# A change to a kernel

A Trainium2 kernel in raw Bass. Each change is traced through the code before it is run; then its result is given, and at the end why.

## The inputs

From the reference program:

~~~python
D_MODEL = 1024
BATCH = 1
SEQ = 256
DEPTH = 1
DEC_BATCH = 1
DEC_SEQ = 2048
PAST_LEN = 256
GRID_W = 64
GLA_HEADS = 4
GLA_DK = 64
GLA_DV = 128
GLA_LOWRANK = 16
GLA_GATE_NORM = 16.0
GLA_CHUNK = 64
ATT_HEADS = 8
ATT_KV_HEADS = 2
HEAD_DIM = 64
ROPE_AXIS_DIM = HEAD_DIM // 2
ROPE_THETA = 10000.0
Q_BLOCK = 128
D_FF = -(-8 * D_MODEL // (3 * 256)) * 256
N_MOD = 6
EPS = 1e-6
SPLIT_SIZES = (GLA_HEADS * GLA_DK, GLA_HEADS * GLA_DK, GLA_HEADS * GLA_DV, GLA_HEADS * GLA_DV,
               2 * GLA_LOWRANK, ATT_HEADS * HEAD_DIM, ATT_KV_HEADS * HEAD_DIM, ATT_KV_HEADS * HEAD_DIM)
D_IN_PROJ = sum(SPLIT_SIZES)
D_MIX = GLA_HEADS * GLA_DV + ATT_HEADS * HEAD_DIM
kernel_name = 'hybrid_gla_gqa_prefix_dit_step'
F32 = jnp.float32
_drawn_inputs = setup_inputs
def setup_inputs(seed: int = 0) -> dict:
    key = jax.random.key(seed)
    ks = jax.random.split(key, 24)
    nrm = jax.random.normal
    D = D_MODEL
    return {
        'x_prompt': nrm(ks[0], (BATCH, SEQ, D), F32),
        'x_sample': nrm(ks[1], (DEC_BATCH, DEC_SEQ, D), F32),
        'cache_k': nrm(ks[2], (DEC_BATCH, DEPTH, PAST_LEN, ATT_KV_HEADS, HEAD_DIM), F32),
        'cache_v': nrm(ks[3], (DEC_BATCH, DEPTH, PAST_LEN, ATT_KV_HEADS, HEAD_DIM), F32),
        'state_gla_fwd': nrm(ks[4], (DEC_BATCH, DEPTH, GLA_HEADS, GLA_DK, GLA_DV), F32),
        'state_gla_bwd': nrm(ks[5], (DEC_BATCH, DEPTH, GLA_HEADS, GLA_DK, GLA_DV), F32),
        'c': nrm(ks[6], (DEC_BATCH, D), F32),
        'c_ctx': nrm(ks[7], (D,), F32),
        'ada_w': nrm(ks[8], (DEPTH, D, N_MOD * D), F32) * D ** -0.5,
        'ada_b': nrm(ks[9], (DEPTH, N_MOD * D), F32) * 0.02,
        'norm1_g': 1.0 + 0.02 * nrm(ks[10], (DEPTH, D), F32),
        'norm2_g': 1.0 + 0.02 * nrm(ks[11], (DEPTH, D), F32),
        'w_in': nrm(ks[12], (DEPTH, D, D_IN_PROJ), F32) * D ** -0.5,
        'w_gk2': nrm(ks[13], (DEPTH, 2, GLA_LOWRANK, GLA_HEADS * GLA_DK), F32) * GLA_LOWRANK ** -0.5,
        'b_gk2': nrm(ks[14], (DEPTH, 2, GLA_HEADS * GLA_DK), F32) * 0.1,
        'gla_norm_g': 1.0 + 0.02 * nrm(ks[15], (DEPTH, GLA_DV), F32),
        'q_norm_g': 1.0 + 0.02 * nrm(ks[16], (DEPTH, HEAD_DIM), F32),
        'k_norm_g': 1.0 + 0.02 * nrm(ks[17], (DEPTH, HEAD_DIM), F32),
        'w_out': nrm(ks[18], (DEPTH, D_MIX, D), F32) * D_MIX ** -0.5,
        'w_ffn1': nrm(ks[19], (DEPTH, D, D_FF), F32) * D ** -0.5,
        'w_ffn3': nrm(ks[20], (DEPTH, D, D_FF), F32) * D ** -0.5,
        'w_ffn2': nrm(ks[21], (DEPTH, D_FF, D), F32) * D_FF ** -0.5,
        'final_g': 1.0 + 0.02 * nrm(ks[22], (D,), F32),
    }
def setup_inputs(seed=0):
    import zlib
    import numpy as np
    out = dict(_drawn_inputs(seed))
    spreads = {}
    factors = {'cache_k': 8.0,
     'cache_v': 8.0,
     'state_gla_fwd': 42.384,
     'state_gla_bwd': 41.289,
     'norm1_g': 3.301,
     'norm2_g': 12.319,
     'gla_norm_g': 7.974,
     'q_norm_g': 8.0,
     'k_norm_g': 8.142,
     'final_g': 7.956}
    for name, (base, spread) in spreads.items():
        noise = np.random.default_rng([zlib.crc32(name.encode()), seed]).standard_normal(out[name].shape)
        drawn = base * np.exp(spread * noise) if base else spread * noise
        out[name] = __import__('jax').numpy.asarray(drawn.astype(out[name].dtype))
    for name, factor in factors.items():
        out[name] = (out[name] * factor).astype(out[name].dtype)
    return out
~~~

## The kernel

This version passes the check below. Parts that the changes do not touch are left out, as marked.

~~~python
from contextlib import ExitStack
import numpy as np
import concourse.bass as bass
from concourse import mybir
F32 = mybir.dt.float32
F32R = mybir.dt.float32r
U32 = mybir.dt.uint32
ALU = mybir.AluOpType
ACT = mybir.ActivationFunctionType
AX = mybir.AxisListType
P = 128
D_MODEL = 1024
KC = D_MODEL // P
T_LAT = 2048
T_CTX = 256
PAST = 256
N_LAT = T_LAT // P
N_CTX = T_CTX // P
NT = N_LAT + N_CTX
GH = 4
DK = 64
DV = 128
LR = 16
AH = 8
KVH = 2
HD = 64
# ... lines 27 to 31 left out
CH = 64
# ... lines 33 to 37 left out
def wait(eng, sem, value):
    if not (isinstance(value, int) and value <= 0):
        eng.wait_ge(sem, value)
# ... lines 41 to 59 left out
def bc(ap, axis, n):
    a = ap.unsqueeze(axis)
    shape = list(a.shape)
    shape[axis] = n
    return a.to_broadcast(shape)
class Names:
    pass
class Phase:
# ... lines 68 to 72 left out
    def semaphores(self, names):
        new = [self.nc.alloc_semaphore(name=f"{self.name}_{n}") for n in names.split()]
        self.handles += new
        return new
# ... lines 77 to 79 left out
    def sb(self, name, shape, dt=F32):
        return self.stack.enter_context(self.nc.sbuf_tensor(f"{self.name}_{name}", shape, dt))
    def ps(self, name, cols=512):
        return self.stack.enter_context(self.nc.psum_tensor(f"{self.name}_{name}", [P, cols], F32))
def modulation(nc, g):
    NCH = N_MOD * D_MODEL // 512
    with ExitStack() as stack:
        ph = Phase(nc, stack, "mod")
        s = ph.s
        (s.rows, s.w0, s.w1, s.silu, s.tr, s.cT, s.acc, s.bias, s.out, s.back, s.mtr, s.mT, s.done) = ph.semaphores(
# ... lines 90 to 104 left out
        with nc.Block() as block:
            @block.sync
            def _(sp):
                sp.dma_start(g.ident[:, :], g.d_ident).then_inc(s.rows, 16)
                sp.dma_start(crow[0:KC, :], g.c.rearrange("a (k p) -> (a k) p", p=P)).then_inc(s.rows, 16)
                sp.dma_start(crow[KC:2 * KC, :], g.c_ctx.rearrange("(k p) -> k p", p=P)).then_inc(s.rows, 16)
                sp.dma_start(nrow[0:KC, :], g.norm1_g.rearrange("l (k p) -> (l k) p", p=P)).then_inc(s.rows, 16)
                sp.dma_start(nrow[KC:2 * KC, :], g.norm2_g.rearrange("l (k p) -> (l k) p", p=P)).then_inc(s.rows, 16)
                for r in range(2):
                    sp.dma_start(adab[r:r + 1, :], g.ada_b).then_inc(s.rows, 16)
                for n in range(2):
                    sp.dma_start(aw[:, n], ada_w[:, :, n * 512:(n + 1) * 512]).then_inc(s.w[n], 16)
                with sp.Fori(1, NCH // 2) as i:
                    for par in range(2):
                        sp.wait_ge(s.acc, i * 2 + (par - 1))
# ... lines 120 to 125 left out
            def _(act):
                act.wait_ge(s.rows, 16 * 7)
                act.activation(srow[:, :], crow[:, :], ACT.Silu).then_inc(s.silu, 1)
            @block.tensor
            def _(pe):
                pe.wait_ge(s.silu, 1)
                pe.transpose(p_tr[:, 0:2 * KC], srow[:, :], g.ident[0:2 * KC, 0:2 * KC])
                pe.transpose(p_tr[:, 2 * KC:4 * KC], nrow[:, :], g.ident[0:2 * KC, 0:2 * KC]).then_inc(s.tr, 1)
                pe.wait_ge(s.cT, 1)
                def chunk(n, half, par):
# ... lines 136 to 139 left out
                    last.then_inc(s.acc, 1)
# ... lines 141 to 146 left out
                pe.transpose(p_tr[:, 64:64 + 2 * N_MOD * KC], modr[:, :], g.ident[0:96, 0:96]).then_inc(s.mtr, 1)
            @block.vector
            def _(dve):
# ... lines 150 to 153 left out
                with dve.Fori(0, NCH // 2) as i:
                    for par in range(2):
                        dve.wait_ge(s.acc, i * 2 + (par + 1))
                        cols = bass.ds(i * 1024 + par * 512, 512)
                        dve.tensor_tensor(mod[:, cols], p_acc[par][0:2, :], adab[:, cols], ALU.add).then_inc(s.bias, 1)
# ... lines 159 to 166 left out
                last.then_inc(s.done, 1)
                dve.wait_ge(s.done, 1)
class Front:
    def __init__(self, ph, s, g, norm, used):
        self.s, self.g, self.norm, self.used = s, g, norm, used
        (s.x0, s.x1, s.sq, s.ms, s.rstd, s.xn, s.tr, s.hT, s.hi, s.split) = ph.semaphores("x0 x1 sq ms rstd xn tr hT hi split")
# ... lines 173 to 178 left out
        self.hi = ph.sb("hi", [P, 2, KC, P], F32R)
        self.lo = ph.sb("lo", [P, 2, KC, P], F32R)
# ... lines 181 to 191 left out
    def normalise(self, dve, T):
        t, half, par = T
        dve.wait_ge(self.s.sq, t + 1)
        dve.tensor_scalar(self.ms[:, par, :], self.ss[:, par, :], 1.0 / D_MODEL, EPS, ALU.mult, ALU.add).then_inc(self.s.ms, 1)
        dve.wait_ge(self.s.rstd, t + 1)
        dve.tensor_scalar(self.x[:, par, :], self.x[:, par, :], self.rstd[:, par, :], None, ALU.mult).then_inc(self.s.xn, 1)
# ... lines 198 to 201 left out
    def transpose(self, pe, T):
        t, half, par = T
        pe.wait_ge(self.s.xn, t + 1)
        wait(pe, self.s.hT, t)
        for k in range(KC):
            last = pe.transpose(self.p_tr[:, k * P:(k + 1) * P], self.x[:, par, k * P:(k + 1) * P], self.g.ident[:, :])
        last.then_inc(self.s.tr, 1)
# ... lines 209 to 217 left out
    def split(self, dve, T):
# ... lines 219 to 221 left out
        dve.tensor_copy(self.hi[:, par], self.hT[:, :, :]).then_inc(self.s.hi, 1)
        dve.wait_ge(self.s.hi, t + 1)
        dve.tensor_tensor(self.lo[:, par], self.hT[:, :, :], self.hi[:, par].bitcast(F32), ALU.subtract).then_inc(self.s.split, 1)
def load_split_weights(ph, s, w_dram, n_k, cols, w_hi, w_lo, stage):
    (s.w0, s.w1, s.w_hi, s.w_lo) = ph.semaphores("w0 w1 w_hi w_lo")
# ... lines 227 to 230 left out
    def act_part(act):
        for k in range(n_k):
            act.wait_ge([s.w0, s.w1][k % 2], 16 * (k // 2 + 1))
            act.activation(w_hi[:, k, :], stage[:, k % 2, 0:cols], ACT.Copy).then_inc(s.w_hi, 1)
# ... lines 235 to 247 left out
def attention_projection(nc, g):
    NH = AH + KVH
    with ExitStack() as stack:
        ph = Phase(nc, stack, "qkv")
        s = ph.s
        (s.gain, s.gmul, s.rope0, s.rope1, s.mq, s.mkv, s.eq, s.ekv, s.psq, s.ssh, s.msh, s.rsh, s.cs, s.qn, s.m1, s.m2,
         s.rot, s.hq, s.lo_q, s.hk, s.lo_k, s.vhi, s.vlo, s.ptr, s.eptr, s.eptk, s.qout0, s.qout1, s.cache) = ph.semaphores(
# ... lines 255 to 282 left out
        with nc.Block() as block:
            @block.sync
            def _(sp):
# ... lines 286 to 313 left out
                sp.wait_ge(s.cache, 16 * 2 * N_CTX)
            @block.scalar
            def _(act):
                w_act(act)
                def step(U):
# ... lines 319 to 322 left out
                    if T := U.at(3):
# ... lines 324 to 326 left out
                        act.activation(qkv[:, par, 0:NQ], p_q[par][:, :], ACT.Copy).then_inc(s.eq, 1)
                        act.wait_ge(s.mkv, t + 1)
                        act.activation(qkv[:, par, NQ:D_ATT], p_kv[:, 0:D_ATT - NQ], ACT.Copy).then_inc(s.ekv, 1)
# ... lines 330 to 333 left out
                    if T := U.at(4):
# ... lines 335 to 340 left out
                        act.activation(qT[:, par], p_t[:, 0:AH * P].rearrange("p (h q) -> p h q", h=AH), ACT.Copy).then_inc(s.eptr, 1)
                        kt = key_tile(t)
                        col = kt * P
                        act.activation(g.keysT[:, :, :, bass.ds(col, P)],
                                       p_t[:, AH * P:(AH + 4) * P].rearrange("p (g a q) -> p g a q", g=KVH, a=2), ACT.Copy).then_inc(s.eptk, 1)
# ... lines 346 to 348 left out
            def _(dve):
# ... lines 350 to 356 left out
                def step(U):
# ... lines 358 to 361 left out
                    if T := U.at(3):
                        t, hf, par = T
                        dve.wait_ge(s.psq, t + 1)
                        dve.tensor_reduce(ssh[:, :], psq[:, :].rearrange("p (h d) -> p h d", d=HD), AX.X, ALU.add).then_inc(s.ssh, 1)
                        dve.wait_ge(s.ssh, t + 1)
                        dve.tensor_scalar(msh[:, :], ssh[:, :], 1.0 / HD, EPS, ALU.mult, ALU.add).then_inc(s.msh, 1)
# ... lines 368 to 373 left out
                        dve.tensor_tensor(qn[:, :, :], qkv[:, par, 0:NH * HD].rearrange("p (h d) -> p h d", d=HD),
                                          bc(rsh[:, :], 2, HD), ALU.mult).then_inc(s.qn, 1)
# ... lines 376 to 379 left out
                        dve.tensor_tensor(m1[:, :, :], qn[:, :, :], cs[:, 0], ALU.mult).then_inc(s.m1, 1)
                        dve.wait_ge(s.m1, t + 1)
                        dve.wait_ge(s.m2, t + 1)
                        dve.tensor_tensor(rot[:, par], m1[:, :, :], m2[:, :, :], ALU.add).then_inc(s.rot, 1)
# ... lines 384 to 386 left out
                        dve.tensor_copy(khl[:, :, 0:2, :], bc(rot[:, par, AH:NH, :], 2, 2)).then_inc(s.hk, 1)
# ... lines 388 to 393 left out
            def _(pool):
                pool.wait_ge(s.gmul, 1)
                def step(U):
                    if T := U.at(0):
                        fr.root(pool, T)
                    if T := U.at(3):
# ... lines 400 to 404 left out
                        pool.tensor_tensor(cs[:, 1], gain[:, 1], bc(rope[:, par, 1, :], 1, NH), ALU.mult).then_inc(s.cs, 1)
# ... lines 406 to 416 left out
            def _(pe):
                pe.wait_ge(s.w_lo, KC)
                def step(U):
                    if T := U.at(1):
                        fr.transpose(pe, T)
                    if T := U.at(2):
# ... lines 423 to 425 left out
                        for k in range(KC):
                            last = split_product(pe, p_q[par][:, :], ((fr.hi[:, par, k], fr.lo[:, par, k]),
                                                 (w_hi[:, k, 0:NQ], w_lo[:, k, 0:NQ])), k == 0, k == KC - 1)
                        last.then_inc(s.mq, 1)
                        wait(pe, s.ekv, t)
                        for k in range(KC):
                            last = split_product(pe, p_kv[:, 0:D_ATT - NQ], ((fr.hi[:, par, k], fr.lo[:, par, k]),
                                                 (w_hi[:, k, NQ:D_ATT], w_lo[:, k, NQ:D_ATT])), k == 0, k == KC - 1)
                        last.then_inc(s.mkv, 1)
                    if T := U.at(3):
                        t, hf, par = T
                        pe.wait_ge(s.lo_q, t + 1)
                        pe.wait_ge(s.lo_k, t + 1)
                        wait(pe, s.eptr, t)
                        wait(pe, s.eptk, t)
                        for h in range(AH):
                            pe.transpose(p_t[:, h * P:(h + 1) * P], qhl[:, h].rearrange("p a d -> p (a d)").bitcast(F32), g.ident[:, :])
                        for n in range(4):
                            last = pe.transpose(p_t[:, (AH + n) * P:(AH + n + 1) * P],
                                                khl[:, n // 2, 2 * (n % 2):2 * (n % 2) + 2, :].rearrange("p a d -> p (a d)").bitcast(F32),
                                                g.ident[:, :])
                        last.then_inc(s.ptr, 1)
                steps(pe, 4, step)
def attention(nc, g):
    G4 = AH // KVH
    NKT = (T_LAT + PAST) // P
    NKC = T_CTX // P
    NS = NKT // 2
    ROW = 4 * P
# ... lines 455 to 469 stand in the diff
        ckp = ph.sb("ckp", [P, 2, KVH, 4, HD], F32R)
        qa = ph.sb("qa", [P, 2, ROW], F32R)
        qb = ph.sb("qb", [P, 2, ROW], F32R)
        mx = ph.sb("mx", [P, 2, G4, FULL + 1])
        wm = ph.sb("wm", [P, 2, G4, P], F32R)
        prob = ph.sb("prob", [P, SLOTS_P, 2 * ROW])
# ... lines 476 to 484 stand in the diff
        p_r = [ph.ps("p_r0"), ph.ps("p_r1")]
        p_o = [ph.ps("p_o0"), ph.ps("p_o1")]
        def unit(n, qt, kv):
            u = Names()
            u.n, u.qt, u.kv = n, qt, kv
            if isinstance(n, int) and n >= L_UNITS:
                m = n - L_UNITS
                u.nds, u.kt0, u.pieces = NKC // 2, NKT, G4 // 2
                u.g0, u.p0, u.a0 = L_UNITS * NS + m, L_UNITS * N_PIECES + m * u.pieces, L_UNITS * (2 * NS - 1) + m
                u.step_no = [L_UNITS * NS + m]
            else:
                u.nds, u.kt0, u.pieces = NS, 0, N_PIECES
                u.g0, u.p0, u.a0 = n * NS, n * N_PIECES, n * (2 * NS - 1)
                u.step_no = [kv * NS + j for j in range(NS)]
            return u
        def of(n):
# ... lines 501 to 507 stand in the diff
                    self.ring = [(s.mx, e.p0 + N_PIECES), (s.aux, e.n + 1)]
            def item(self, sem, count):
                bank, before = self.index % 2, self.ring[0]
                self.index += 1
                self.ring = [self.ring[1], (sem, count)]
                return p_r[bank], before
            def pieces(self, v, i0, n):
                return [(v, i, self.item(s.mx, v.p0 + (i + 1))) for i in range(i0, i0 + n)]
# ... lines 516 to 528 stand in the diff
            def unit_steps(self, e, v):
                i0 = 0
                for j in range(e.nds):
                    n = 0
                    if v is not None:
                        n = min(PLAN[j], v.pieces - i0) if e.nds > 1 else v.pieces
                    yield self.step(e, j, v, i0, n, v is not None and j == e.nds - 1)
                    i0 += n
        def schedule(eng, step):
            w = Walk()
            step(w.step(None, 0, of(0), 0, N_PIECES, True))
            for n in range(2):
                for S in w.unit_steps(of(n), of(n + 1)):
                    step(S)
            with eng.Fori(1, N_LAT - 1) as qt:
                e = unit(qt * 2, qt, 0)
                w = Walk(e)
                m = unit(qt * 2 + 1, qt, 1)
                for S in w.unit_steps(e, m):
                    step(S)
                for S in w.unit_steps(m, unit(qt * 2 + 2, qt + 1, 0)):
                    step(S)
            w = Walk(of(L_UNITS - 2))
            for n in range(L_UNITS - 2, U_UNITS):
                for S in w.unit_steps(of(n), of(n + 1) if n + 1 < U_UNITS else None):
                    step(S)
            for _ in range(5):
                step(w.step(None, 0, None, 0, 0, False))
        with nc.Block() as block:
            @block.sync
            def _(sp):
                for t in range(2):
                    sp.dma_start(ckr[:, t].rearrange("p g d -> p (g d)"), g.cache_k[t * P:(t + 1) * P, :]).then_inc(s.ck, 16)
                    sp.dma_start(cvr[:, t].rearrange("p g d -> p (g d)"), g.cache_v[t * P:(t + 1) * P, :]).then_inc(s.cv, 16)
                def load(v):
                    src = g.qT_tile(v.qt)[:, v.kv * ROW:(v.kv + 1) * ROW]
                    sp.dma_start(qa[:, v.kv, :].bitcast(F32), src).then_inc(s.q[v.kv], 16)
                    sp.dma_start(qb[0:HD, v.kv, :].bitcast(F32), src[0:HD, :]).then_inc(s.q[v.kv], 16)
                def step(S):
                    if S.now is None:
                        if S.turn:
                            load(S.turn[0])
                        return
                    e, j = S.now
                    if j == 0 and not (isinstance(e.n, int) and e.n == U_UNITS - 1):
                        wait(sp, s.st, e.g0)
                        n = e.n + 1
                        load(unit(n, e.qt + e.kv, 1 - e.kv))
                schedule(sp, step)
            @block.gpsimd
            def _(pool):
                def step(S):
                    if S.now:
                        e, j = S.now
                        sl = e.step_no[j] % SLOTS_P
                        before = e.a0 + 2 * j - 1
                        pool.wait_ge(s.ex, e.g0 + (j + 1))
                        a, b = prob[:, sl, 0:ROW], prob[:, sl, ROW:2 * ROW]
                        if j == 0:
                            wait(pool, s.ls, e.n - 1)
                            pool.tensor_tensor(acc[:, e.kv, :], a, b, ALU.add).then_inc(s.acc, 1)
                        else:
                            pool.wait_ge(s.acc, before)
# ... lines 592 to 599 stand in the diff
                for kv in range(KVH):
                    pool.wait_ge(s.out[kv], 16 * NT)
            @block.tensor
            def _(pe):
                pe.wait_ge(s.ckl, 1)
                for t in range(2):
                    for n in range(4):
                        last = pe.transpose(p_s[0][:, (t * 4 + n) * P:(t * 4 + n + 1) * P],
                                            ckp[:, t, n // 2, 2 * (n % 2):2 * (n % 2) + 2, :].rearrange("p a d -> p (a d)").bitcast(F32),
                                            g.ident[:, :])
                last.then_inc(s.ctr, 1)
                pe.wait_ge(s.cte, 2)
                def piece(v, i, item):
                    bank, before = item
                    if i == 0:
                        pe.wait_ge(s.q[v.kv], v.qt * 32 + 32)
                    if before:
                        pe.wait_ge(*before)
                    if v.nds > 1 and i < G4 * FULL:
                        h, c = i // FULL, i % FULL
                        pe.matmul(bank[:, :], qa[:, v.kv, h * P:(h + 1) * P], g.keysT[:, v.kv, 0, c * ROW:(c + 1) * ROW],
                                  start=True, stop=True).then_inc(s.piece, 1)
                    else:
                        h0 = 2 * (i - G4 * FULL if v.nds > 1 else i)
                        k0 = (v.kt0 + 2 * (v.nds - 1)) * P
                        for n in range(2):
                            last = pe.matmul(bank[:, n * 2 * P:(n + 1) * 2 * P], qa[:, v.kv, (h0 + n) * P:(h0 + n + 1) * P],
                                             g.keysT[:, v.kv, 0, k0:k0 + 2 * P], start=True, stop=True)
                        last.then_inc(s.piece, 1)
                def step(S):
                    for v, i, item in S.early:
                        piece(v, i, item)
                    if S.turn:
                        v, (bank, before) = S.turn
                        pe.wait_ge(s.nm, v.n + 1)
                        pe.wait_ge(*before)
                        for h in range(G4):
                            last = pe.transpose(bank[:, h * P:(h + 1) * P], wm[:, v.kv, h, :].bitcast(F32), g.ident[:, :])
                        last.then_inc(s.turn, 1)
                    if S.now:
                        e, j = S.now
                        if j == 0:
                            pe.wait_ge(s.aux, e.n + 1)
                            pe.wait_ge(s.q[e.kv], e.qt * 32 + 32)
                        wait(pe, s.ex, e.g0 + (j - 1))
                        bank = p_s[e.step_no[j] % 2]
                        for i in range(2):
                            kt = slice((e.kt0 + 2 * j + i) * P, (e.kt0 + 2 * j + i + 1) * P)
                            pe.matmul(bank[:, i * ROW:(i + 1) * ROW], g.keysT[:, e.kv, 0, kt], qa[:, e.kv, :], start=True, stop=False)
                            last = pe.matmul(bank[:, i * ROW:(i + 1) * ROW], g.keysT[:, e.kv, 1, kt], qb[:, e.kv, :], start=False, stop=True)
                        last.then_inc(s.st, 1)
                    if S.fin:
# ... lines 652 to 658 stand in the diff
                        pe.wait_ge(s.lo, b.g0 + (j + 1))
                        if j == 0:
                            wait(pe, s.osum, b.n - 1)
                        sl = b.step_no[j] % SLOTS_P
                        for i in range(2):
                            v = g.vals[:, (b.kt0 + 2 * j + i) * KVH + b.kv, :]
                            cols = slice(i * ROW, (i + 1) * ROW)
                            pe.matmul(p_o[b.kv][:, :], v, thi[:, sl, cols], start=j == 0 and i == 0, stop=False)
                            last = pe.matmul(p_o[b.kv][:, :], v, tlo[:, sl, cols], start=False, stop=j == b.nds - 1 and i == 1)
                            if i == 1:
                                last.then_inc(s.pv, 1)
                            if pieces:
                                piece(*pieces.pop(0))
                    for p in pieces:
                        piece(*p)
                schedule(pe, step)
            @block.scalar
            def _(act):
                act.wait_ge(s.ctr, 1)
                for t in range(2):
                    act.activation(g.keysT[:, :, :, (N_LAT + t) * P:(N_LAT + t + 1) * P],
                                   p_s[0][:, t * 512:(t + 1) * 512].rearrange("p (g a q) -> p g a q", g=KVH, a=2), ACT.Copy).then_inc(s.cte, 1)
                def step(S):
                    if S.turn:
                        v, (bank, _) = S.turn
# ... lines 684 to 689 stand in the diff
                        act.wait_ge(s.st, e.g0 + (j + 1))
                        wait(act, s.lo, e.g0 + (j - SLOTS_P + 1))
                        if j >= SLOTS_P:
                            act.wait_ge(s.acc, e.a0 + (2 * (j - SLOTS_P) + 1))
                        elif e.nds > 1:
                            wait(act, s.acc, e.a0 + 2 * (j - SLOTS_P + 1))
                        else:
                            act.wait_ge(s.acc, e.a0)
                        act.activation(prob[:, sl, :], p_s[e.step_no[j] % 2][:, :], ACT.Exp).then_inc(s.ex, 1)
# ... lines 699 to 709 stand in the diff
                dve.memset(ones[:, :], 1.0)
                dve.memset(wm[:, :, :, :].bitcast(F32), 0.0).then_inc(s.zero, 1)
                for t in range(2):
                    constant_parts(dve, ckp[:, t])
                dve.wait_ge(s.cv, 32)
                for t in range(2):
                    v_here = g.vals[:, (N_LAT + t) * KVH:(N_LAT + t + 1) * KVH, :]
                    dve.tensor_copy(v_here[:, :, 0:HD], cvr[:, t]).then_inc(s.ckh, 1)
                dve.wait_ge(s.ck, 32)
                for t in range(2):
                    dve.tensor_copy(ckp[:, t, :, 0:2, :], bc(ckr[:, t], 2, 2)).then_inc(s.ckh, 1)
                dve.wait_ge(s.ckh, 4)
                for t in range(2):
                    v_here = g.vals[:, (N_LAT + t) * KVH:(N_LAT + t + 1) * KVH, :]
                    dve.tensor_tensor(v_here[:, :, HD:2 * HD], cvr[:, t], v_here[:, :, 0:HD].bitcast(F32), ALU.subtract)
                    last = dve.tensor_tensor(ckp[:, t, :, 2, :], ckr[:, t], ckp[:, t, :, 0, :].bitcast(F32), ALU.subtract)
                last.then_inc(s.ckl, 1)
                dve.wait_ge(s.zero, 1)
                def piece(v, i, item):
                    bank = item[0]
                    if i == 0:
                        wait(dve, s.nm, v.n - 1)
                    dve.wait_ge(s.piece, v.p0 + (i + 1))
                    if v.nds > 1 and i < G4 * FULL:
                        h, c = i // FULL, i % FULL
                        dve.tensor_reduce(mx[:, v.kv, h, c:c + 1], bank[:, :], AX.X, ALU.max).then_inc(s.mx, 1)
                    else:
                        h0 = 2 * (i - G4 * FULL if v.nds > 1 else i)
                        dve.tensor_reduce(mx[:, v.kv, h0:h0 + 2, FULL], bank[:, :].rearrange("p (h k) -> p h k", h=2), AX.X, ALU.max).then_inc(s.mx, 1)
                    if i == v.pieces - 1:
                        dve.wait_ge(s.mx, v.p0 + v.pieces)
                        wait(dve, s.turn, v.n - 1)
                        parts = mx[:, v.kv, :, :] if v.nds > 1 else mx[:, v.kv, :, FULL:FULL + 1]
                        dve.tensor_reduce(wm[:, v.kv, :, HD], parts, AX.X, ALU.max).then_inc(s.nm, 1)
                def step(S):
                    for p in S.early:
                        piece(*p)
                    if S.low:
                        b, j = S.low
# ... lines 749 to 756 stand in the diff
                        sv = osb[:, :].rearrange("p (n e q) -> p n e q", e=2, q=P)
# ... lines 758 to 778 stand in the diff
def gla_projection(nc, g):
    NB = 4
    BW = D_GLA // NB
    with ExitStack() as stack:
        ph = Phase(nc, stack, "gp")
        s = ph.s
        (s.b0, s.b1, s.b2, s.b3, s.e0, s.e1, s.e2, s.e3, s.o0, s.o1) = ph.semaphores(
            "b0 b1 b2 b3 e0 e1 e2 e3 o0 o1")
        b, e, o = [s.b0, s.b1, s.b2, s.b3], [s.e0, s.e1, s.e2, s.e3], [s.o0, s.o1]
        fr = Front(ph, s, g, 0, b[NB - 1])
        w_hi = ph.sb("w_hi", [P, KC, D_GLA], F32R)
        w_lo = ph.sb("w_lo", [P, KC, D_GLA], F32R)
        stage = ph.sb("stage", [P, 2, D_GLA])
        out = ph.sb("out", [P, 2, D_GLA])
        p_b = [ph.ps(f"p_b{j}") for j in range(NB)]
        w_sp, w_act, w_dve = load_split_weights(ph, s, g.w_in[0, :, 0:D_GLA], KC, D_GLA, w_hi, w_lo, stage)
        def evacuate(eng, copy, T, banks):
            t, hf, par = T
            for j in banks:
                eng.wait_ge(b[j], t + 1)
                if not (isinstance(t, int) and t < 2):
                    eng.wait_ge(o[par], hf * 16)
                copy(out[:, par, j * BW:(j + 1) * BW], p_b[j][:, 0:BW]).then_inc(e[j], 1)
        with nc.Block() as block:
            @block.sync
            def _(sp):
                w_sp(sp)
# ... lines 806 to 863 left out
def gla_states(nc, g):
    NG = 2 * GH * DK
    with ExitStack() as stack:
        ph = Phase(nc, stack, "gs")
        s = ph.s
        (s.const, s.wgz, s.in0, s.in1, s.v0, s.v1, s.lrp, s.lrT, s.gk, s.ab, s.ex1, s.ln, s.mn, s.gate, s.cum, s.dec,
         s.e1, s.e2, s.e3, s.edec, s.qs, s.qt, s.kt, s.ke, s.tq, s.tk, s.u, s.etq, s.etk, s.scan, s.ub, s.out0, s.out1,
         s.init, s.z, s.back, s.fin) = ph.semaphores(
# ... lines 872 to 887 left out
        qt = ph.sb("qt", [P, GH, 2, DK])
# ... lines 889 to 900 left out
        with nc.Block() as block:
            @block.sync
            def _(sp):
# ... lines 904 to 929 left out
                sp.wait_ge(s.out0, 16 * (NT // 2))
                sp.wait_ge(s.out1, 16 * (NT // 2))
                sp.wait_ge(s.back, 1)
                for n, (out, idx) in enumerate(((g.new_f, slot_of(T_CTX // CH, True)), (g.new_b, slot_of(-1, True)))):
                    sp.dma_start(out.rearrange("h k v -> k h v"), g.states[n * DK:(n + 1) * DK, idx]).then_inc(s.fin, 16)
                sp.wait_ge(s.fin, 32)
            @block.gpsimd
            def _(pool):
                pool.memset(wg[:, :, :, :], 0.0).then_inc(s.wgz, 1)
                def step(U):
                    if T := U.at(2):
# ... lines 941 to 943 left out
                        pool.tensor_tensor(ke[:, :, :, :], bc(qk[:, par, GH * DK:V0].rearrange("p (h d) -> p h d", h=GH), 2, 2),
                                           e3[:, :, :, :], ALU.mult).then_inc(s.ke, 1)
                steps(pool, 4, step)
            @block.tensor
            def _(pe):
                pe.wait_ge(s.const, 16 * 6)
                def step(U):
                    if T := U.at(1):
# ... lines 952 to 955 left out
                        pe.transpose(p_a[0:2 * LR, 0:P], lr[:, par, :], g.ident[:, :]).then_inc(s.lrp, 1)
# ... lines 957 to 974 left out
                    if T := U.at(3):
                        t, hf, par = T
                        pe.wait_ge(s.qt, t + 1)
# ... lines 978 to 990 left out
                        for c in range(2):
                            rows = slice(c * CH, (c + 1) * CH)
# ... lines 993 to 998 left out
            def _(act):
                def step(U):
# ... lines 1001 to 1021 left out
                    if T := U.at(3):
# ... lines 1023 to 1026 left out
                        act.activation(qkT[:, par, :, 0, :], p_q[:, :].rearrange("p (h q) -> p h q", h=GH), ACT.Copy).then_inc(s.etq, 1)
                        act.wait_ge(s.tk, t + 1)
                        act.activation(qkT[:, par, :, 1, :], p_k[:, :].rearrange("p (h q) -> p h q", h=GH), ACT.Copy).then_inc(s.etk, 1)
# ... lines 1030 to 1040 left out
            def _(dve):
# ... lines 1042 to 1047 left out
                def step(U):
# ... lines 1049 to 1053 left out
                    if T := U.at(2):
                        t, hf, par = T
                        dve.tensor_scalar(qs[:, :, :], qk[:, par, 0:GH * DK].rearrange("p (h d) -> p h d", h=GH), DK ** -0.5, None,
                                          ALU.mult).then_inc(s.qs, 1)
# ... lines 1058 to 1060 left out
                        dve.tensor_tensor(qt[:, :, :, :], bc(qs[:, :, :], 2, 2), e1[:, :, :, :], ALU.mult).then_inc(s.qt, 1)
                        dve.wait_ge(s.e2, t + 1)
                        wait(dve, s.tk, t)
                        dve.tensor_tensor(kt[:, :, :, :], bc(qk[:, par, GH * DK:V0].rearrange("p (h d) -> p h d", h=GH), 2, 2),
                                          e2[:, :, :, :], ALU.mult).then_inc(s.kt, 1)
# ... lines 1066 to 1071 left out
                    if T := U.at(3):
# ... lines 1073 to 1077 left out
                        for c in range(2):
# ... lines 1079 to 1082 left out
                            for h in range(GH):
                                idx = slot_of(chunk + c, ctx)
                                state = lambda i: g.states[0:DK, bass.ds(i, 1), h, :].rearrange("p o v -> p (o v)")
                                dve.scalar_tensor_tensor(state(idx + 1), state(idx), g.decay[0:DK, h, bass.ds(2 * t + c, 1)],
                                                         p_u[c][0:DK, h * DV:(h + 1) * DV], ALU.mult, ALU.add).then_inc(s.scan, 1)
# ... lines 1088 to 1108 left out
def gla_outputs(nc, g):
    with ExitStack() as stack:
        ph = Phase(nc, stack, "go")
        s = ph.s
        (s.const, s.z0, s.qk0, s.qk1, s.vo0, s.vo1, s.af, s.abk, s.mf, s.mb, s.o, s.sq, s.ss, s.ms, s.rs, s.on, s.sg,
         s.gg, s.mix, s.tr, s.et, s.st0, s.st1) = ph.semaphores(
            "const z0 qk0 qk1 vo0 vo1 af abk mf mb o sq ss ms rs on sg gg mix tr et st0 st1")
        s.qk, s.vo, s.st = [s.qk0, s.qk1], [s.vo0, s.vo1], [s.st0, s.st1]
# ... lines 1117 to 1134 left out
        p_o = [ph.ps("p_o0"), ph.ps("p_o1")]
        p_m = ph.ps("p_m")
        V0 = 2 * GH * DK
        with nc.Block() as block:
            @block.sync
            def _(sp):
# ... lines 1141 to 1143 left out
                def step(U):
                    if T := U.at(3):
                        t, hf, par = T
                        sp.wait_ge(s.et, t + 1)
                        sp.dma_start(g.mix_tile(t)[:, 0:GH * P], mT[:, par, :]).then_inc(s.st[par], 16)
# ... lines 1149 to 1158 left out
                for par in range(2):
                    sp.wait_ge(s.st[par], 16 * (NT // 2))
            @block.gpsimd
            def _(pool):
                pool.wait_ge(s.const, 32)
                def step(U):
                    if T := U.at(1):
# ... lines 1166 to 1168 left out
                        pool.tensor_tensor(gg[:, :, :], sg[:, :, :], bc(gg_[:, :], 1, GH), ALU.mult).then_inc(s.gg, 1)
# ... lines 1170 to 1173 left out
            def _(pe):
                def step(U):
                    if T := U.at(1):
# ... lines 1177 to 1179 left out
                        for r, (bank, done, free) in enumerate(((p_f, s.af, s.mf), (p_b, s.abk, s.mb))):
                            wait(pe, free, t)
                            rows = slice(r * DK, (r + 1) * DK)
                            for h in range(GH):
                                last = pe.matmul(bank[:, h * P:(h + 1) * P], kT[rows, par, h, :], qp[rows, par, h, 0:4:3, :], start=True, stop=True)
                            last.then_inc(done, 1)
# ... lines 1186 to 1210 left out
            def _(act):
                def step(U):
                    if T := U.at(1):
# ... lines 1214 to 1219 left out
                        act.activation(sq[:, :, :].rearrange("p h v -> p (h v)"), p_o[par][:, :], ACT.Square).then_inc(s.sq, 1)
                    if T := U.at(2):
                        t, hf, par = T
                        act.wait_ge(s.tr, t + 1)
                        if not (isinstance(t, int) and t < 2):
                            act.wait_ge(s.st[par], hf * 16)
                        act.activation(mT[:, par, :], p_m[:, :], ACT.Copy).then_inc(s.et, 1)
                steps(act, 3, step)
            @block.vector
            def _(dve):
                dve.memset(qp[:, :, :, 1:3, :], 0.0).then_inc(s.z0, 1)
                dve.wait_ge(s.const, 32)
                def step(U):
                    if T := U.at(1):
                        t, hf, par = T
                        for r, (bank, done, to, got) in enumerate(((p_f, s.mf, af, s.af), (p_b, s.mb, ab, s.abk))):
                            dve.wait_ge(got, t + 1)
                            wait(dve, s.o, t - 1)
                            dve.tensor_tensor(to[:, par].bitcast(U32), bank[:, :].rearrange("p (h q) -> p h q", h=GH).bitcast(U32),
                                              bc(mask[:, r, :], 1, GH), ALU.bitwise_and).then_inc(done, 1)
                        dve.wait_ge(s.sq, t + 1)
                        dve.tensor_reduce(ss[:, :], sq[:, :, :], AX.X, ALU.add).then_inc(s.ss, 1)
                        dve.wait_ge(s.ss, t + 1)
                        dve.tensor_scalar(ms[:, :], ss[:, :], 1.0 / DV, EPS, ALU.mult, ALU.add).then_inc(s.ms, 1)
                        dve.wait_ge(s.rs, t + 1)
                        dve.tensor_tensor(on[:, :, :], p_o[par][:, :].rearrange("p (h v) -> p h v", h=GH), bc(rs[:, :], 2, DV),
                                          ALU.mult).then_inc(s.on, 1)
# ... lines 1247 to 1249 left out
                        dve.tensor_tensor(mix[:, :, :], on[:, :, :], gg[:, :, :], ALU.mult).then_inc(s.mix, 1)
                steps(dve, 3, step)
def output_projection(nc, g):
    with ExitStack() as stack:
        ph = Phase(nc, stack, "op")
        s = ph.s
        (s.gates, s.m0, s.m1, s.x0, s.x1, s.mhi, s.mlo, s.y0, s.y1, s.g0, s.g1, s.r, s.xs0, s.xs1, s.sq, s.ms, s.rstd,
         s.xn, s.tr, s.hT, s.hs0, s.hs1) = ph.semaphores(
# ... lines 1258 to 1278 left out
        with nc.Block() as block:
# ... lines 1280 to 1335 left out
            def _(act):
                w_act(act)
                def step(U):
                    if T := U.at(0):
# ... lines 1340 to 1342 left out
                        act.activation(mhi[:, par], m[:, par], ACT.Copy).then_inc(s.mhi, 1)
# ... lines 1344 to 1360 left out
            def _(dve):
                w_dve(dve)
                dve.wait_ge(s.gates, 32)
                def step(U):
# ... lines 1365 to 1368 left out
                    if T := U.at(2):
                        t, hf, par = T
                        c = cond_of(t)
                        for n in range(2):
                            dve.wait_ge(s.y[n], t + 1)
                            cols = slice(n * 512, (n + 1) * 512)
                            dve.tensor_tensor(y[:, cols], p_y[par][n][:, :], gate[:, c, cols], ALU.mult).then_inc(s.gt[n], 1)
# ... lines 1376 to 1387 left out
def feed_forward(nc, g):
    BT = 512
    BTT = BT // P
# ... lines 1391 to 1395 left out
    with ExitStack() as stack:
        ph = Phase(nc, stack, "ff")
# ... lines 1398 to 1418 left out
        bank = [ph.ps(f"p{j}") for j in range(8)]
# ... lines 1420 to 1440 left out
        with nc.Block() as block:
# ... lines 1442 to 1562 left out
            def _(dve):
# ... lines 1564 to 1568 left out
                def residual(b, n):
                    nt = width(b) // P
                    cols = slice(n * HN, (n + 1) * HN)
                    for t in range(nt):
                        done = b * (2 * BTT) + (n * nt + t)
# ... lines 1574 to 1581 left out
                def final_norm(b):
                    for t in range(width(b) // P):
                        done = b * BTT + t
# ... lines 1585 to 1588 left out
                def gated(b, f, par):
# ... lines 1590 to 1594 left out
                    hi = ghi[:, bass.ds(f, 1), 0:bt].rearrange("p o q -> p (o q)")
                    lo = glo[:, bass.ds(f, 1), 0:bt].rearrange("p o q -> p (o q)")
# ... lines 1597 to 1625 left out
def hybrid_block(nc, a, outs, consts):
    with ExitStack() as top:
# ... lines 1628 to 1665 left out
        g.ident = top.enter_context(nc.sbuf_tensor("ident", [P, P], F32))
# ... lines 1667 to 1685 left out
def _constants():
# ... lines 1687 to 1692 left out
    inv = (np.float32(10000.0) ** (-np.arange(0, 2 * half, 2, dtype=np.float32) / np.float32(2 * half))).astype(np.float32)
# ... lines 1694 to 1723 left out
~~~

## The check

Each version is built for the chip and then run in the instruction-level simulator with its race detector on. The run must end, and the outputs must be finite and agree with the reference within bounds. A version can fail by a data race, a semaphore race, a deadlock, NaN or inf, wrong values, a read of memory that it has not written, or a refusal by the build. The simulator fills memory that was never written with NaN and refuses most reads of bytes that still belong to an earlier tile.

## Change 1, to the kernel above

~~~diff
--- before.py
+++ after.py
@@ -455,15 +455,15 @@
     SLOTS_P = 6
     FULL = T_LAT // ROW
     N_PIECES = G4 * FULL + G4 // 2
-    PLAN = [0, 2, 2, 3, 3, 3, 3, 2, 0]
+    PLAN = [1, 2, 2, 3, 2, 3, 3, 2, 0]
     L_UNITS = 2 * N_LAT
     U_UNITS = 2 * NT
     with ExitStack() as stack:
         ph = Phase(nc, stack, "att")
         s = ph.s
         (s.zero, s.ck, s.cv, s.ckh, s.ckl, s.ctr, s.cte, s.q0, s.q1, s.piece, s.mx, s.nm, s.turn, s.aux, s.st, s.ex, s.hi, s.lo,
-         s.pv, s.acc, s.ls, s.inv, s.osb, s.osum, s.oo, s.out0, s.out1) = ph.semaphores(
-            "zero ck cv ckh ckl ctr cte q0 q1 piece mx nm turn aux st ex hi lo pv acc ls inv osb osum oo out0 out1")
+         s.pv, s.acc, s.ls, s.rec, s.lb, s.tsums, s.osb, s.osum, s.oo, s.out0, s.out1) = ph.semaphores(
+            "zero ck cv ckh ckl ctr cte q0 q1 piece mx nm turn aux st ex hi lo pv acc ls rec lb tsums osb osum oo out0 out1")
         s.q, s.out = [s.q0, s.q1], [s.out0, s.out1]
         ckr = ph.sb("ckr", [P, 2, KVH, HD])
         cvr = ph.sb("cvr", [P, 2, KVH, HD])
@@ -476,9 +476,10 @@
         thi = ph.sb("thi", [P, SLOTS_P, 2 * ROW], F32R)
         tlo = ph.sb("tlo", [P, SLOTS_P, 2 * ROW], F32R)
         acc = ph.sb("acc", [P, 2, ROW])
-        ones = ph.sb("ones", [P, P])
-        inv = ph.sb("inv", [P, 2, P])
+        ones = ph.sb("ones", [P, 1])
         osb = ph.sb("osb", [HD, ROW])
+        rec = ph.sb("rec", [P, G4])
+        lb = ph.sb("lb", [P, G4, HD])
         osum = ph.sb("osum", [P, 2, P])
         oo = ph.sb("oo", [P, 2, 2 * P])
         p_s = [ph.ps("p_s0", 2 * ROW), ph.ps("p_s1", 2 * ROW)]
@@ -501,7 +502,7 @@
             return unit(n, n // 2, n % 2)
         class Walk:
             def __init__(self, e=None):
-                self.index, self.fin, self.out, self.done, self.ring = 1, None, None, [None, None, None], [None, None]
+                self.index, self.fin, self.out, self.store, self.done, self.ring = 1, None, None, None, [None, None, None], [None, None]
                 if e is not None:
                     b = unit(e.n - 1, e.qt - 1, 1)
                     self.index, self.done = 0, [(b, NS - 3), (b, NS - 2), (b, NS - 1)]
@@ -516,13 +517,15 @@
             def step(self, e, j, v, i0, n, turn):
                 S = Names()
                 S.now = (e, j) if e is not None else None
-                S.low, S.val, S.fin, S.out = self.done[1], self.done[0], None, self.out
+                S.low, S.val, S.fin = self.done[1], self.done[0], None
                 S.early = self.pieces(v, i0, n) if n and (e is None or e.nds == 1) else []
                 S.turn = (v, self.item(s.aux, v.n + 1)) if turn else None
                 if self.fin is not None:
-                    S.fin = (self.fin, self.item(s.inv, self.fin.n + 1))
+                    S.fin = (self.fin, self.item(s.rec, self.fin.n + 1))
+                S.turn_sums = (self.out, self.item(s.oo, self.out.n + 1)) if self.out is not None else None
                 S.max = self.pieces(v, i0, n) if n and not S.early else []
-                self.out = self.fin
+                S.store = self.store
+                self.store, self.out = self.out, self.fin
                 self.fin = S.val[0] if S.val is not None and S.val[1] == S.val[0].nds - 1 else None
                 self.done = [self.done[1], self.done[2], S.now]
                 return S
@@ -592,8 +595,13 @@
                             pool.tensor_tensor(acc[:, e.kv, :], acc[:, e.kv, :], a, ALU.add).then_inc(s.acc, 1)
                             pool.wait_ge(s.acc, before + 1)
                             pool.tensor_tensor(acc[:, e.kv, :], acc[:, e.kv, :], b, ALU.add).then_inc(s.acc, 1)
-                    if S.out:
-                        b = S.out
+                    if S.fin:
+                        b = S.fin[0]
+                        pool.wait_ge(s.rec, b.n + 1)
+                        wait(pool, s.tsums, b.n)
+                        pool.tensor_copy(lb[:, :, :], bc(rec[:, :], 2, HD)).then_inc(s.lb, 1)
+                    if S.store:
+                        b = S.store
                         pool.wait_ge(s.oo, b.n + 1)
                         pool.dma_start(g.mix_tile(b.qt)[:, (4 + 2 * b.kv) * P:(6 + 2 * b.kv) * P], oo[:, b.kv, :]).then_inc(s.out[b.kv], 16)
                 schedule(pool, step)
@@ -652,7 +660,16 @@
                         b, (bank, before) = S.fin
                         pe.wait_ge(s.acc, b.a0 + (2 * b.nds - 1))
                         pe.wait_ge(*before)
-                        pe.matmul(bank[:, :], ones[:, :], acc[:, b.kv, :], start=True, stop=True).then_inc(s.ls, 1)
+                        for h in range(G4):
+                            last = pe.matmul(bank[:, h:h + 1], acc[:, b.kv, h * P:(h + 1) * P], ones[:, 0:1], start=True, stop=True)
+                        last.then_inc(s.ls, 1)
+                    if S.turn_sums:
+                        b, (bank, before) = S.turn_sums
+                        pe.wait_ge(s.lb, b.n + 1)
+                        pe.wait_ge(*before)
+                        for n in range(2):
+                            last = pe.transpose(bank[:, n * P:(n + 1) * P], lb[:, 2 * n:2 * n + 2, :].rearrange("p h d -> p (h d)"), g.ident[:, :])
+                        last.then_inc(s.tsums, 1)
                     pieces = list(S.max)
                     if S.val:
                         b, j = S.val
@@ -684,6 +701,11 @@
                         act.wait_ge(s.turn, v.n + 1)
                         wait(act, s.st, v.g0 - (NS if v.nds > 1 else 1))
                         act.activation(qb[HD:P, v.kv, :], bank[HD:P, :], ACT.Copy).then_inc(s.aux, 1)
+                    if S.fin:
+                        b = S.fin[0]
+                        act.wait_ge(s.pv, b.g0 + b.nds)
+                        wait(act, s.osum, b.n)
+                        act.activation(osb[:, :], p_o[b.kv][HD:P, :], ACT.Copy).then_inc(s.osb, 1)
                     if S.now:
                         e, j = S.now
                         sl = e.step_no[j] % SLOTS_P
@@ -699,11 +721,6 @@
                         act.wait_ge(s.ex, e.g0 + (j + 1))
                         wait(act, s.pv, e.g0 + (j - SLOTS_P + 1))
                         act.activation(thi[:, sl, :], prob[:, sl, :], ACT.Copy).then_inc(s.hi, 1)
-                    if S.fin:
-                        b = S.fin[0]
-                        act.wait_ge(s.pv, b.g0 + b.nds)
-                        wait(act, s.osum, b.n)
-                        act.activation(osb[:, :], p_o[b.kv][HD:P, :], ACT.Copy).then_inc(s.osb, 1)
                 schedule(act, step)
             @block.vector
             def _(dve):
@@ -749,8 +766,8 @@
                         sl = b.step_no[j] % SLOTS_P
                         dve.wait_ge(s.hi, b.g0 + (j + 1))
                         dve.tensor_tensor(tlo[:, sl, :], prob[:, sl, :], thi[:, sl, :].bitcast(F32), ALU.subtract).then_inc(s.lo, 1)
-                    if S.out:
-                        b = S.out
+                    if S.fin:
+                        b, (bank, _) = S.fin
                         dve.wait_ge(s.osb, b.n + 1)
                         wait(dve, s.oo, b.n)
                         ov = p_o[b.kv][0:HD, :].rearrange("p (n e q) -> p n e q", e=2, q=P)
@@ -758,21 +775,16 @@
                         for e in range(2):
                             last = dve.tensor_tensor(osum[e * HD:(e + 1) * HD, :, :], ov[:, :, e, :], sv[:, :, e, :], ALU.add)
                         last.then_inc(s.osum, 1)
+                        dve.wait_ge(s.ls, b.n + 1)
+                        wait(dve, s.lb, b.n)
+                        dve.reciprocal(rec[:, :], bank[:, 0:G4]).then_inc(s.rec, 1)
+                    if S.turn_sums:
+                        b, (bank, _) = S.turn_sums
                         dve.wait_ge(s.osum, b.n + 1)
-                        dve.wait_ge(s.inv, b.n + 1)
+                        dve.wait_ge(s.tsums, b.n + 1)
                         if not (isinstance(b.qt, int) and b.qt == 0):
                             dve.wait_ge(s.out[b.kv], b.qt * 16)
-                        dve.tensor_tensor(oo[:, b.kv, :], osum[:, :, :].rearrange("p n q -> p (n q)"),
-                                          inv[:, :, :].rearrange("p n q -> p (n q)"), ALU.mult).then_inc(s.oo, 1)
-                    if S.fin:
-                        b, (bank, _) = S.fin
-                        dve.wait_ge(s.ls, b.n + 1)
-                        wait(dve, s.oo, b.n)
-                        lv = bank[:, :].rearrange("p (n e q) -> p n e q", e=2, q=P)
-                        for e in range(2):
-                            rows = slice(e * HD, (e + 1) * HD)
-                            last = dve.reciprocal(inv[rows, :, :], lv[rows, :, e, :])
-                        last.then_inc(s.inv, 1)
+                        dve.tensor_tensor(oo[:, b.kv, :], osum[:, :, :].rearrange("p n q -> p (n q)"), bank[:, 0:2 * P], ALU.mult).then_inc(s.oo, 1)
                     for p in S.max:
                         piece(*p)
                 schedule(dve, step)
~~~

### Trace

1. Hunks in order:
- `PLAN` is redistributed. Semaphore `inv` goes; `rec`, `lb`, `tsums` arrive.
- `ones` shrinks to [P,1], `inv` goes, and `rec` [P,4] and `lb` [P,4,64] arrive.
- `Walk` gains `store`. `S.fin` carries an item on `s.rec`, a new item `S.turn_sums` signals `s.oo`, and `S.out` becomes `S.store`.
- Pool copies `rec` into `lb` at fin and stores `oo` at `S.store`.
- PE makes four one-column sums at fin and two transposes of `lb` at turn_sums.
- ACT moves the `osb` copy ahead of the exp.
- DVE does osum and the reciprocal at fin, and the product at turn_sums.

2. `PLAN`. `N_PIECES` = 4*4 + 2 = 18. Old sum: 0+2+2+3+3+3+3+2+0 = 18. New sum: 1+2+2+3+2+3+3+2+0 = 18. For unit 31 with v = 32 (2 pieces), `min(PLAN[j], v.pieces - i0)` gives 1, 1, 0 and so on. The piece at j = 0 needs `s.q` for unit n+1. SP issues that load at j = 0 after `wait(sp, s.st, e.g0)`, which counts only earlier steps, so no cycle arises there.

3. Bank parity. Do `Walk(e)` at index 0 and its ring still match the previous walk? The first step has 18 pieces and a turn from index 1, reaching 20. Unit 0 adds 19 (39). Unit 1 adds 18 + turn + fin + sums = 21 (60), which is even. Its last two items are the final piece (58, bank 0) and the turn (59, bank 1), matching ring `(s.mx, e.p0 + N_PIECES), (s.aux, e.n + 1)`. A loop trip adds 42, also even. The old code reached 59 here, so its index 0 fell on the bank of the turn. That was covered by PE's `pe.wait_ge(s.aux, e.n + 1)` at j = 0. The new numbering is aligned.

4. Item order. The walk numbers early, turn, fin, sums, max. PE executes early, turn, now, fin, sums, max; DVE executes early, low, fin, sums, max. The bank after fin is guarded by `s.rec` and after sums by `s.oo`, each incremented by the DVE reader of that bank. The order agrees.

5. Operands. The fp32 matmul takes acc[:, 128 columns] as stationary and ones[:, 0:1] as moving, giving 128 partitions by one column, inside one bank. `lb[:, 2n:2n+2, :]` is 128 columns; its transpose puts head 2n on partitions 0-63 and head 2n+1 on 64-127, matching `osum[e*HD...]`. The final product has one SBUF and one PSUM input. Pool's new copy touches only `rec` and `lb`, both SBUF, so the Trainium skill's PSUM page, which bars GpSimd from PSUM, is respected.

6. Reuse of buffers:
- `rec` is written after `wait(dve, s.lb, b.n)`, and read after `s.rec` reaches n+1.
- `lb` is written after `s.tsums` reaches n, and read after `s.lb` reaches n+1.
- `osum` is written after `s.oo` reaches n. `osb` is written after `s.osum` reaches n.
- `acc` is reused after `wait(pool, s.ls, e.n - 1)`, and `ls` now follows four matmuls; the Trainium skill's TensorE page says matmuls complete in order.
- `p_o[kv]` is reused after `wait(pe, s.osum, b.n - 1)`.

All close. Space does not grow.

7. Does ACT's earlier `osb` copy create a cycle? At step k it waits `s.pv >= b.g0 + b.nds`, and the last of those comes from PE's val at step k-1. That val needs `s.lo` of a step already exponentiated. Neither needs ACT's exp of step k. DVE's fin needs `osb` and `ls`; `ls` needs `acc` of an older unit. No cycle.

8. Timing in the middle. For unit n, last step j = 8: val is three steps later (j = 2 of n+1), because `S.val` is `done[0]`. Then `S.fin` is at j = 3, turn_sums at j = 4 and `S.store` at j = 5. All of it ends before the unit boundary, so `Walk(e)` starting with `store` None loses nothing.

9. Timing at the tail. Call unit 31's j = 8 step K. Context units have one step each: 32 at K+1, 33 at K+2, 34 at K+3, 35 at K+4. The drain is the unchanged `for _ in range(5): step(w.step(None, 0, None, 0, 0, False))`, which is K+5 through K+9.
- Unit 35: val at K+7, and `self.fin` = 35 at the end of K+7.
- K+8: `S.fin` = 35. At its end `self.store, self.out = self.out, self.fin` gives store = 34, out = 35.
- K+9: turn_sums = 35, `S.store = self.store` = 34. At its end store = 35.
- K+10 would deliver `S.store` = 35, but no such step is made.

The old code used `S.out` for both product and DMA, at K+9, which exactly fitted five drain steps.

10. Consequence. Is the missing DMA waited for? Pool's DMA for unit n increments `s.out[b.kv]` by 16. kv 1 units are 1, 3, ..., 35, eighteen in all (NT = 18). Stores are issued for 1 through 33, seventeen, so `s.out[1]` stops at 272. After the schedule stands `for kv in range(KVH): pool.wait_ge(s.out[kv], 16 * NT)`, needing 288. For kv 0, unit 34 stores at K+9, so 288 arrives. The kv 1 wait has no remaining increment anywhere in the printed attention code.

11. Could an earlier DVE wait on `s.out` stop first? Unit 35's product needs `s.out[1] >= 17*16` = 272, met by unit 33's store at K+8. So DVE finishes, and Pool alone hangs at its last wait.

12. Weighing. Banks, operand rules and buffer reuse close in steps 3 to 6. The missing sixth drain step is certain on every schedule: unit 35's result is never stored and Pool waits for 288 with 272 reached. The missing columns in the mix tile could only show later, after a phase that cannot end. The forecast is a hang at Pool's final wait on `s.out[1]`.

Verdict before the run: it deadlocks (chance of passing: 3 in 100).

### Result

The version deadlocked.

~~~text
DeadlockException: Deadlock detected!
simulate(): machine quiescent with 8 timeline(s) still parked — deadlock:
  Core 0: PE waits for PL, PL waits for PE.
  The program has branches, so an instruction said to be still to come may never run.
  Core 0: PE is stuck at I-3723 (EventSemaphore, just before kernel.py:671): att_lb (Sem122) is 31 and must be >= 32. PL I-2556 (TensorCopy, kernel.py:602) would add 1, but comes 2 instructions after I-2553, where PL is stuck; 4 more instructions would add to it.
  Core 0: PL is stuck at I-2553 (TensorTensor, kernel.py:592): att_ls (Sem120) is 33 and must be >= 34. PE I-3737 (Matmult, kernel.py:664) would add 1, but comes 12 instructions after I-3723, where PE is stuck; 2 more instructions would add to it.
  Core 0: DVE is stuck at I-4953 (TensorTensor, kernel.py:776): att_oo (Sem126) is 31 and must be >= 32. DVE I-4961 (TensorTensor, kernel.py:787) would add 1, but comes 5 instructions after this wait, on the same engine; 4 more instructions would add to it.
  Core 0: ACT is stuck at I-4343 (EventSemaphore, just before kernel.py:708): att_pv (Sem118) is 289 and must be >= 290. PE I-3731 (Matmult, kernel.py:684) would add 1, but comes 7 instructions after I-3723, where PE is stuck; 2 more instructions would add to it.
  Core 0: SP is stuck at I-5013 (EventSemaphore, just after kernel.py:569): barrier_Pool_Activation_PE_DVE_SP_release (Sem97) is 0 and must be >= 1. PL I-5016 (EventSemaphore, just before kernel.py:78) would add 4, but co
~~~

## Trying a fix

The message, cut off in SP's line, shows two cycles. Call unit 31's last step K. At K+4 Pool handles unit 35's `acc` before unit 31's new `lb` copy; it waits for `att_ls` 34, unit 33's sums, at K+6 on PE. PE is at K+5, needing `att_lb` 32. At K+5 DVE handles unit 32's fin first: its `osum` needs `att_oo` 32, unit 31's product, later in that step. One-step units make fin and `S.turn_sums` coincide; change 1 placed both blocks too late. Pool must copy first and DVE must multiply first. Dropping either wait would expose `acc` or `osum` to overwriting. The `S.store` slip of steps 9 to 11 is separate and needs a sixth drain step.

~~~diff
--- before.py
+++ after.py
@@ -556,5 +556,5 @@
                 for S in w.unit_steps(of(n), of(n + 1) if n + 1 < U_UNITS else None):
                     step(S)
-            for _ in range(5):
+            for _ in range(6):
                 step(w.step(None, 0, None, 0, 0, False))
         with nc.Block() as block:
@@ -582,4 +582,9 @@
             def _(pool):
                 def step(S):
+                    if S.fin:
+                        b = S.fin[0]
+                        pool.wait_ge(s.rec, b.n + 1)
+                        wait(pool, s.tsums, b.n)
+                        pool.tensor_copy(lb[:, :, :], bc(rec[:, :], 2, HD)).then_inc(s.lb, 1)
                     if S.now:
                         e, j = S.now
@@ -596,9 +601,4 @@
                             pool.wait_ge(s.acc, before + 1)
                             pool.tensor_tensor(acc[:, e.kv, :], acc[:, e.kv, :], b, ALU.add).then_inc(s.acc, 1)
-                    if S.fin:
-                        b = S.fin[0]
-                        pool.wait_ge(s.rec, b.n + 1)
-                        wait(pool, s.tsums, b.n)
-                        pool.tensor_copy(lb[:, :, :], bc(rec[:, :], 2, HD)).then_inc(s.lb, 1)
                     if S.store:
                         b = S.store
@@ -767,4 +767,11 @@
                         dve.wait_ge(s.hi, b.g0 + (j + 1))
                         dve.tensor_tensor(tlo[:, sl, :], prob[:, sl, :], thi[:, sl, :].bitcast(F32), ALU.subtract).then_inc(s.lo, 1)
+                    if S.turn_sums:
+                        b, (bank, _) = S.turn_sums
+                        dve.wait_ge(s.osum, b.n + 1)
+                        dve.wait_ge(s.tsums, b.n + 1)
+                        if not (isinstance(b.qt, int) and b.qt == 0):
+                            dve.wait_ge(s.out[b.kv], b.qt * 16)
+                        dve.tensor_tensor(oo[:, b.kv, :], osum[:, :, :].rearrange("p n q -> p (n q)"), bank[:, 0:2 * P], ALU.mult).then_inc(s.oo, 1)
                     if S.fin:
                         b, (bank, _) = S.fin
@@ -779,11 +786,4 @@
                         wait(dve, s.lb, b.n)
                         dve.reciprocal(rec[:, :], bank[:, 0:G4]).then_inc(s.rec, 1)
-                    if S.turn_sums:
-                        b, (bank, _) = S.turn_sums
-                        dve.wait_ge(s.osum, b.n + 1)
-                        dve.wait_ge(s.tsums, b.n + 1)
-                        if not (isinstance(b.qt, int) and b.qt == 0):
-                            dve.wait_ge(s.out[b.kv], b.qt * 16)
-                        dve.tensor_tensor(oo[:, b.kv, :], osum[:, :, :].rearrange("p n q -> p (n q)"), bank[:, 0:2 * P], ALU.mult).then_inc(s.oo, 1)
                     for p in S.max:
                         piece(*p)
~~~

Pool copies unit 31's `lb` before blocking on `s.ls`, and DVE frees `osum` before refilling it. PE's K+6 fin then needs only unit 32's reciprocal, which no longer depends on unit 35's `acc`. The banks keep their guards, since PE and the numbering stay unchanged. Step K+10 brings `s.out[1]` to 288. The remaining risk is a race or wrong value that the deadlock hid, which weighs little against the closed chain of waits. Chance of passing: 86 in 100.

The patched version passed the check.

The pass confirms that the patch cures both blocks in the simulator; it was not run on a chip. All waits are kept, and Pool now makes each `lb` copy before any `acc` sum of the same step. "needs only unit 32's reciprocal" is false: PE's fin also waits on `s.acc` for unit 33. No run tested a hunk alone, `range(6)` included.

## Why change 1 failed

The rule comes from the code: a wait cannot be met by an instruction queued behind it, or behind another engine's wait that depends on it. Before the change PE's sums waited for no Pool copy, and on DVE the `S.out` product stood ahead of the fin block. A second rule: the drain must reach the last unit's `S.store`. The waits are explicit and engines take them in program order, so a chip would hang as well.

The trace in hindsight. The forecast of a deadlock was right, but its cause was wrong for this message: step 9 decided it through the missing sixth drain step, which lies beyond the point where the engines stopped. Its count of 272 against 288 holds only as if both blocks were absent, and the patched version removes that fault with `range(6)`; its hang was not run.

Step 6, "All close", is false: the `osum` and `acc` waits do not close at the tail. Step 7 asked only about ACT's earlier `osb` copy, and its "No cycle" holds for that: ACT is in neither block, and the patched version keeps the move. Its list of the waits of DVE's fin, "`osb` and `ls`", leaves out `oo` and `lb`, and `oo` is where DVE stops.

In step 10, "Stores are issued for 1 through 33", that `s.out[1]` "stops at 272", and "so 288 arrives" for kv 0 are false: Pool stops in step K+4, before unit 31 is stored at K+6. Step 11, "DVE finishes, and Pool alone hangs at its last wait", is false: DVE, Pool and PE all stop earlier. In step 12, that buffer reuse closes, that 272 is reached and that the hang is "at Pool's final wait on `s.out[1]`" are false: Pool never gets there.

To carry over. When a software pipeline gains a stage, unroll the shortest units at its tail on every engine, and check that the instruction that meets each reuse wait is queued neither behind that wait nor behind another engine's wait that depends on it. Count the drain steps as well.
